# A change to a kernel

A Trainium2 kernel in raw Bass. Each change is traced through the code before it is run; then its result is given, and at the end why.

## The inputs

From the reference program:

~~~python
D_MODEL = 1024
BATCH = 1
SEQ = 512
DEPTH = 1
CHUNK = 64
MIX_WIDTH = D_MODEL
LRU_WIDTH = MIX_WIDTH // 2
ATT_WIDTH = MIX_WIDTH - LRU_WIDTH
LRU_BLOCKS = 8
LRU_BLOCK_W = LRU_WIDTH // LRU_BLOCKS
CONV_W = 4
LRU_C = 8.0
ATT_HEADS = 8
ATT_HEAD_DIM = ATT_WIDTH // ATT_HEADS
Q_BLOCK = 128
D_FF = -(-8 * D_MODEL // (3 * 256)) * 256
IN_COLS = 2 * LRU_WIDTH + 3 * ATT_WIDTH
EPS = 1e-6
GRID_W = 64
HEAD_DIM = 64
NA_HEADS = 8
NA_KH_MAX = 8
NA_KW = 16
NA_QBLK = 16
NA_BAND = 2 * NA_KW
NA_W = NA_HEADS * HEAD_DIM
GQA_HEADS = 8
GQA_KV_HEADS = 2
GQA_QBLK = 128
ROPE_THETA = 10000.0
GQA_Q_W = GQA_HEADS * HEAD_DIM
GQA_KV_W = GQA_KV_HEADS * HEAD_DIM
MEM_TOKENS = 256
MEM_HEADS = 4
MEM_HEAD_DIM = 128
MEM_W = MEM_HEADS * MEM_HEAD_DIM
N_BRANCH = 3
BRANCH_WIDTH = 512
GATE_W = N_BRANCH * D_MODEL
IN_W = 3 * NA_W + GQA_Q_W + 2 * GQA_KV_W + MEM_W + GATE_W
N_EXPERTS = 16
EC_CAPACITY_FACTOR = 2
D_FF_EXPERT = 1024
LN_EPS = 1e-5
RMS_EPS = 1e-6
NEG_INF = -1e30
def setup_inputs(seed=0):
    out = dict(first_inputs(seed))
    for name, value in second_inputs(seed + 1).items():
        if name != "x":
            out[name + "_2"] = value
    return out
def setup_inputs(seed=0):
    import zlib
    import numpy as np
    out = dict(_drawn_inputs(seed))
    spreads = {}
    factors = {'b_rg': 8.0,
     'b_ig': 8.0,
     'b_gate_2': 8.0,
     'na_rpb_2': 28.167,
     'gqa_q_gain_2': 8.0,
     'gqa_k_gain_2': 8.0,
     'ln2_b_2': 2.751}
    for name, (base, spread) in spreads.items():
        noise = np.random.default_rng([zlib.crc32(name.encode()), seed]).standard_normal(out[name].shape)
        drawn = base * np.exp(spread * noise) if base else spread * noise
        out[name] = __import__('jax').numpy.asarray(drawn.astype(out[name].dtype))
    for name, factor in factors.items():
        out[name] = (out[name] * factor).astype(out[name].dtype)
    return out
~~~

## The kernel

This version passes the check below. Parts that the changes do not touch are left out, as marked.

~~~python
from contextlib import ExitStack
import numpy as np
import concourse.bass as bass
from concourse import mybir
P = 128
S = 512
D = 1024
KT = D // P
TT = S // P
UC = 256
DFF = 2816
E = 16
CAP = 64
DFE = 1024
M = 256
QE = 4
RS = 8
ALPHA = 2.0 ** 0.25
NEG = -1e30
F32 = mybir.dt.float32
F32R = mybir.dt.float32r
U32 = mybir.dt.uint32
ALU = mybir.AluOpType
ACT = mybir.ActivationFunctionType
AX = mybir.AxisListType.X
C_ID, C_LT, C_NEG, C_NAM, C_ONE, C_TC = 0, 128, 256, 384, 480, 608
C_EPS6, C_EPS5, C_COS, C_SIN, C_IOTA = 612, 613, 614, 742, 870
C_N1 = C_IOTA
C_N = C_IOTA + S
V_GMIX, V_GFFN, V_CW, V_CB, V_BRG, V_BIG, V_LAM, V_GLRU, V_GATT, V_BG, V_GQ = 0, 8, 16, 32, 36, 40, 44, 48, 52, 56, 80
V_N = 80 + 128
class Step:
    def __init__(self, kind, counts, after=None, kw=None, dst=None, src=None,
                 u=None, w=None, c0=0, K=KT, mode=None, evac=None, nt=S, row0=0, who=(), r0=0,
                 dh=None, dl=None, nf=0, T=TT, k0=0, cols=UC, scale=None, perm=False, f32=False, const=1.0, n0=0,
                 d=0, grow=None, rows=None,
                 att=None, h=0, half=0, n=0, hs=(), qt=(), nkt=(), a=None):
        self.kind, self.counts, self.after, self.kw, self.dst, self.src = kind, counts, after, kw, dst, src
# ... lines 39 to 43 left out
        self.k0, self.cols = k0, cols
        self.att, self.h, self.half, self.n, self.qt, self.nkt, self.a = att, h, half, n, qt, nkt, a
        self.hs = hs
        self.c = self.o = None
def number(plan):
    at = {}
    for st in plan:
        st.at = dict(at)
        for s, n in st.counts.items():
            at[s] = at.get(s, 0) + n
        st.end = dict(at)
    return at
def build(nc, x, w_in, w_out, w_ffn_in, w_ffn_out, mem, w_in2, w_memkv, w_branch, w_out2, w_router,
# ... lines 57 to 59 left out
    def at(name, kb, shape, dt=F32):
        return nc.alloc_sbuf_tensor_at(name, shape, dt, offset=base + int(kb * 1024), align_bytes=32)
    def sem(name):
        return ctx.enter_context(nc.semaphore(name))
    XH = at("XH", 0, [P, KT, S], F32R)
    XL = at("XL", 16, [P, KT, S], F32R)
    YSQ = at("YSQ", 24, [P, 4, S])
    X2T = at("X2T", 0, [P, KT, S])
    WH = at("WH", 32, [P, 2, KT * UC], F32R)
    WL = at("WL", 48, [P, 2, KT * UC], F32R)
    AH = at("AH", 64, [P, KT, S], F32R)
    AL = at("AL", 80, [P, KT, S], F32R)
    XN = at("XN", 64, [P, TT, D])
    MH = at("MH", 144.5, [P, KT, M], F32R)
    ML = at("ML", 152.5, [P, KT, M], F32R)
    LX = at("LX", 64, [P, 4, 3 + S])
    LTH = at("LTH", 64, [P, 4, S])
    LG = at("LG", 72.25, [P, 4, S])
    LC = at("LC", 80.5, [P, 4, S])
    LI = at("LI", 88.5, [P, 4, S])
    YL_ = at("YL_", 80.5, [P, 4, S])
    SE = at("SE", 64, [P, 2, 2, S])
    SK = at("SK", 72, [P, 2, 2, S])
    SC = at("SC", 92, [P, 2, S + 1])
    RBC = at("RBC", 88.5, [P, S])
    MSK = at("MSK", 205.5, [P, S])
    YH2 = at("YH2", 64, [P, 4, S], F32R)
    YL2 = at("YL2", 80, [P, 4, S], F32R)
    TMP = at("TMP", 189.5, [P, 4, S])
    VN = at("VN", 72, [P, TT, 512])
    GQT = at("GQT", 88, [P, TT, 512])
    R0 = 96.5
    LR = at("LR", R0 + 40, [P, 4, S])
    MEMT = at("MEMT", R0 + 40, [P, 2, D])
    RAW = at("RAW", R0, [P, 2, KT * UC])
    RING = at("RING", R0, [P, RS, 2048])
    ONCE = {n: at(f"ONCE{n}", kb, [P, 2048]) for n, kb in ((6, 36), (7, 44), (10, 197.5), (11, 181.5), (12, 189.5))}
    QT = at("QT", R0 + 16, [P, 4, S])
    KTT = at("KTT", R0 + 24, [P, 4, S])
    VT = at("VT", R0 + 32, [P, TT, 512])
    YT = at("YT", R0 + 40, [P, TT, 512])
    FG = at("FG", R0 + 16, [P, 2, S])
    FP = at("FP", R0 + 20, [P, 2, S])
    VB = at("VB", R0 + 32, [P, 4, 2, 512])
    QG = at("QG", R0 + 16, [P, 4, S])
    KG = at("KG", R0 + 24, [P, 2, S])
    QM = at("QM", R0 + 32, [P, 4, S])
    RT = at("RT", R0 + 48, [P, 3, 640])
    GFIN = at("GFIN", R0 + 16, [P, D])
    LNR = at("LNR", 64, [P, 2, D])
    GT = at("GT", 72, [P, 2, 2, S])
    MG = at("MG", R0 + 48, [P, KT, S])
    X = at("X", 160.5, [P, TT, D])
    B48 = at("B48", 160.5, [P, 8, 8, 48])
    CST = at("CST", 176.5, [P, C_N1])
    VEC = at("VEC", 180, [P, V_N])
    ST = at("ST", 181, [P, 128])
    MKT = at("MKT", 181.5, [P, 4, M])
    MV = at("MV", 185.5, [P, 2, 512])
    PB = at("PB", 189.5, [P, 2, 2, S])
    SN = PB[:, :, :, M:]
    PT = at("PT", 197.5, [P, 4, 256])
    KVT = at("KVT", 201.5, [P, TT, 256])
    BD = at("BD", 201.5, [P, 2, 4, P])
    YH3 = at("YH3", 160.5, [P, 4, S], F32R)
    YL3 = at("YL3", 168.5, [P, 4, S], F32R)
    IDB = at("IDB", 0, [P, E * CAP])
    OHT = at("OHT", 4, [P, TT, QE * CAP], F32R)
    XS = at("XS", 8, [P, KT, QE, CAP])
    SS = at("SS", 24, [P, 2, S], F32R)
    HT = at("HT", 28, [P, 2, KT, CAP])
    GUS = at("GUS", 36, [CAP, 4 * 512])
    LOH = at("LOH", 44, [CAP, 4 * 512])
    SG = at("SG", 52, [CAP, DFE])
    YHM = at("YHM", 56, [P, 2, D], F32R)
    YLM = at("YLM", 197.5, [P, 2, D], F32R)
    IOTA = at("IOTA", 205.5, [P, S])
    GCOL = at("GCOL", 180.8125, [P, E])
    ICOL = at("ICOL", 180.875, [P, E])
    LN2R = at("LN2R", 0, [P, 2, D])
    AF = at("AF", 56, [E, S])
    VAL = at("VAL", 58, [E, 2 * CAP])
    IDX = at("IDX", 58.5, [E, 2 * CAP])
    IDU = at("IDU", 59, [E, CAP], U32)
    WR = at("WR", 60, [P, KT, E])
    LGT = at("LGT", 61, [P, TT, E])
    X2H = at("X2H", 64, [P, TT, D], F32R)
    X2L = at("X2L", 80, [P, TT, D], F32R)
    ps = [ctx.enter_context(nc.psum_tensor(f"bank{i}", [P, 512], F32)) for i in range(8)]
    LIN, SB, TR, PV = ps[0:3], ps[3:5], ps[5:7], ps[7]
    TXB = [TR[0], TR[1], SB[0], SB[1]]
    ident = CST[:, C_ID:C_ID + P]
    ones = CST[:, C_ONE:C_ONE + P]
    def vec(c, n=1):
        return VEC[:, c:c + n]
    raw_in = [sem(f"raw_in{i}") for i in range(2)]
    names = """w_hi w_lo res evA evD act_hi act_lo tx_ps tx_hi tx_lo ms sd rc nrm conv gmm sig
               lexp lgl lt lm2 lsq lin lrec ysq yn yhi ylo qk mx e_ab msk p tr ptA ptD pv o rope rxn rope_p
               ms_hi ms_lo saved band x2h x2l xal lgp lgs afp af top ixp icc rcp pn ohi""".split()
    names.extend(["rms_q", "rsd_q"])
    s = {n: sem(n) for n in names}
    x_in = [sem(f"x_in{t}") for t in range(TT)]
    consts_in, mem_in, rows_in, b48_in, xre_in, out_in, bd_in, bd0, moe_in = (
        sem(n) for n in "consts_in mem_in rows_in b48_in xre_in out_in bd_in bd0 moe_in".split())
    xd = nc.dram_tensor("x_saved", (S, D), F32, kind="Internal").ap().rearrange("(t p) d -> p t d", p=P)
    win_rpb = nc.dram_tensor("win_rpb", (16, 120, 48), F32, kind="Internal").ap()
    win_in = sem("win_in")
    rows2_in = sem("rows2_in")
    wr_in = sem("wr_in")
    def wait(e, name, values, less=0):
        v = values.get(name, 0) - less
        if v > 0:
            e.wait_ge(s[name], v)
    plan = []
    units, results, txs = [], [], []
    narrow = []
    lin_of, prev_of = [], []
    def add(kind, counts, **kw):
        st = Step(kind, counts, **kw)
        plan.append(st)
        return st
    def unit(w, c0, K, mode, evac, dst=None, src="x", nt=S, row0=0, k0=0, split=False, **kw):
        nres = {"F": 2, "T": nt // 256, "wide": TT}[mode]
        sh = []
        for r in range(nres):
            if evac == "ffn":
                sh.append("act" if r == 0 else "dve")
            elif evac in ("accX", "mixX", "branch"):
                sh.append("dve")
            elif evac in ("gate", "naq", "scaled"):
                sh.append("act")
            else:
                sh.append("act" if (r + len(units)) % 2 else "dve")
        counts = dict(w_hi=1, w_lo=1, res=nres, evA=sh.count("act"), evD=sh.count("dve"))
        if evac == "ffn":
            counts.update(act_hi=1, act_lo=1)
        if split:
            counts.update(res=1, evA=int(sh[0] == "act"), evD=int(sh[0] == "dve"))
        st = add("unit", counts, u=len(units), w=w, c0=c0, K=K, mode=mode, evac=evac, dst=dst, src=src,
                 nt=nt, row0=row0, who=sh, r0=len(results), k0=k0, cols=512 if mode == "wide" else UC, kw=kw)
        units.append(st)
        take_banks(st)
        st.now = (0,) if split else range(nres)
        return st
    def rest(st):
        more = add("rest", dict(res=1, evA=int(st.who[1] == "act"), evD=int(st.who[1] == "dve")), a=st)
        more.now = (1,)
        return more
    def in_two(*args, **kw):
        made = []
        return [lambda: made.append(unit(*args, split=True, **kw)), lambda: rest(made[0])]
    def take_banks(st):
        for r in range(len(st.who)):
            b = (len(results) if not lin_of else lin_of[-1] + 1) % (2 if narrow else 3)
            prev_of.append(max((i for i, c in enumerate(lin_of) if c == b), default=None))
            lin_of.append(b)
            results.append((st, r))
    def tx(src, dh, dl, nf, T, scale=None, perm=False, f32=False, const=1.0, **kw):
        st = add("tx", dict(tx_ps=nf, tx_hi=nf, tx_lo=0 if f32 else nf), src=src, dh=dh, dl=dl, nf=nf,
                 T=T, scale=scale, perm=perm, f32=f32, const=const, n0=len(txs), kw=kw)
        txs.extend([st] * nf)
        return st
    def rms(src, dst, d, grow=None, **kw):
        return add("rms", dict(sd=1, rc=1, nrm=TT), src=src, dst=dst, d=d, grow=grow, kw=kw)
    atts = []
    def attention(kind, heads, halves, fill, after):
        n = heads * halves
        mine = []
        narrow.append(True)
        def s_step(i):
            h, half = divmod(i, halves)
            if kind == "stick":
                half = halves - 1 - half
            a = add("S", dict(qk=2), att=kind, h=h, half=half, n=len(atts), after=after(i), r0=len(results))
            a.counts.update(dict(e_ab=2) if kind == "stick" else dict(mx=2))
            if kind != "mem":
                a.hs, a.qt = [2 * h, 2 * h + 1], [half, half]
            else:
                a.hs, a.qt = [h, h], [2 * half, 2 * half + 1]
            a.nkt = [half + 1] * 2 if kind == "stick" else [4, 4] if kind == "gqa" else [2, 2]
            mine.append(a)
            atts.append(a)
        def w_step(i):
            add("W", dict(p=2), a=mine[i])
        def x_step(i):
            add("X", dict(p=2), a=mine[i])
        def n_step(i):
            mine[i].norm = add("N", dict(rcp=1, pn=1), a=mine[i])
        def fill_step(i):
            for f in fill.get(i, ()):
                f()
        def t_step(i):
            add("T", dict(tr=1), a=mine[i])
        def c_step(i):
            mine[i].c = add("C", dict(ptA=1, ptD=int(mine[i].nkt[1] > 2)), a=mine[i])
        def o_step(i):
            mine[i].o = add("O", dict(pv=1, o=1, ohi=int(kind != "stick")), a=mine[i])
        turn = (((s_step, 0), (w_step, 0), (t_step, 1), (c_step, 1), (o_step, 2), (fill_step, 0)) if kind == "stick" else
                ((s_step, 0), (t_step, 2), (c_step, 2), (x_step, 0), (n_step, 1), (fill_step, 0), (o_step, 2)))
        for i in range(n + max(lag for _, lag in turn)):
            for f, lag in turn:
                if f is fill_step or 0 <= i - lag < n:
                    f(i - lag)
        narrow.clear()
        return mine[-1].o
    win, win2 = w_in[0], w_in2[0]
    def memk(j):
        return lambda: unit(w_memkv[0], UC * j, KT, "F", "copy", dst=lambda r: MKT[:, 2 * j + r, :], src="m", nt=M)
    def memv(j):
        return lambda: unit(w_memkv[0], 512 + UC * j, KT, "T", "copy", dst=lambda r: MV[:, :, UC * j:UC * j + UC],
                            src="m", nt=M)
    rms(X, XN, D, ready=x_in)
    tx(XN, XH, XL, KT, TT, scale=V_GMIX, feeds="x")
    for j in range(2):
        unit(win, UC * j, KT, "F", "copy", dst=lambda r, j=j: LX[:, 2 * j + r, 3:])
        if j == 0:
            tx(MEMT, MH, ML, KT, 2, landed=(mem_in, 16))
    lxu = plan[-1]
    conv = add("conv", dict(conv=1), after=lxu)
    for j in range(2):
        unit(win, 512 + UC * j, KT, "F", "copy", dst=lambda r, j=j: LG[:, 2 * j + r, :])
    lgu = plan[-1]
    add("lgate", dict(gmm=8, sig=8), after=lgu)
    def queries(j):
        return unit(win, 1024 + UC * j, KT, "F", "scaled", dst=lambda r: QT[:, 2 * j + r, :], scale=0.125)
    def keys(j):
        return unit(win, 1536 + UC * j, KT, "F", "copy", dst=lambda r: KTT[:, 2 * j + r, :])
    def vals(j):
        return unit(win, 2048 + UC * j, KT, "T", "copy", dst=lambda r: VT[:, 2 * r:2 * r + 2, UC * j:UC * j + UC])
    qkv = []
    queries(0)
    add("ldecay", dict(lexp=1, lgl=1, lt=1, lm2=1), after=lgu)
    keys(0)
    add("lroot", dict(lsq=2, lin=1), after=lgu)
    add("lscan", dict(lrec=1), after=lgu)
    qkv.append(vals(0))
    add("sigset", {})
    def norm_sum():
        st = add("lnorm", dict(res=1, evA=1, yn=1), after=qkv[1], who=["act"], r0=len(results))
        take_banks(st)
    def out_half(j, h):
        return unit(w_out[0], 512 * j, 4, "wide", "accX", src=("xl", "xa")[h], row0=512 * h)
    fill = {0: [lambda: queries(1)], 2: [lambda: keys(1)], 4: [lambda: qkv.append(vals(1))],
            6: [lambda: add("lsquare", dict(ysq=1), after=qkv[1])], 7: [norm_sum],
            9: [lambda: add("lsplit", dict(yhi=4, ylo=4), after=qkv[1])], 10: [memk(0)], 12: [memk(1)],
            14: [lambda: out_half(0, 0)]}
    last = attention("stick", 4, 4, fill, lambda i: qkv[i // 8])
    rms(YT, YT, 512, after=last)
    out_half(1, 0)
    tx(YT, XH[:, 4:8], XL[:, 4:8], 4, TT, scale=V_GATT, feeds="xa")
    for j in range(2):
        out_half(j, 1)
    rms(X, XN, D, after=plan[-1])
    memv(0)()
    tx(XN, XH, XL, KT, TT, scale=V_GFFN, feeds="x")
    for f0, nf in ((0, 8), (8, 8), (16, 6)):
        for f in range(f0, f0 + nf):
            unit(w_ffn_in[0], P * f, KT, "F", "ffn", f=f - f0)
        for k0 in (0, 4):
            for j in range(2):
                unit(w_ffn_out[0], 512 * j, min(4, nf - k0), "wide", "accX", src="a", k0=k0, row0=P * (f0 + k0))
    fin = rms(X, X, D, grow=GFIN, after=plan[-1])
    mem_last = memv(1)()
    save = add("save", dict(saved=16))
    txx = tx(X, XH, XL, KT, TT, norm=fin)
    def naq(j):
        return (win2, UC * j, KT, "F", "naq"), dict(dst=lambda r: QT[:, 2 * j + r, :])
    def nak(j):
        return (win2, 512 + UC * j, KT, "F", "copy"), dict(dst=lambda r: KTT[:, 2 * j + r, :])
    def nav(j):
        return (win2, 1024 + UC * j, KT, "T", "copy"), dict(dst=lambda r: VN[:, 2 * r:2 * r + 2, UC * j:UC * j + UC])
    def gqm(j):
        return (win2, 2304 + UC * j, KT, "F", "scaled"), dict(dst=lambda r: QM[:, 2 * j + r, :], scale=float(P) ** -0.5)
    def gate_home(g, j):
        return MG[:, 2 * j:2 * j + 2, :] if g == 0 else GT[:, j % 2, :, :]
    def gate(g, j):
        return (win2, 2816 + D * g + UC * j, KT, "F", "gate"), dict(g=g, j=j)
    def branch(g, j):
        return (w_branch[0, g], UC * j, 4, "F", "branch"), dict(src=f"y{g}", g=g, j=j)
    def whole(part):
        args, kw = part
        return unit(*args, **kw)
    def pieces_of(*parts):
        return [f for args, kw in parts for f in in_two(*args, **kw)]
    bands = []
    def na_band():
        bands.append(add("band", dict(band=16 * 16), half=len(bands)))
    for j in range(2):
        unit(win2, 1536 + UC * j, KT, "T", "copy", dst=lambda r, j=j: GQT[:, 2 * r:2 * r + 2, UC * j:UC * j + UC])
    kvu = unit(win2, 2048, KT, "T", "copy", dst=lambda r: KVT[:, 2 * r:2 * r + 2, :])
    def rope_tile(t):
        add("rope", dict(rope=1, rxn=1, rope_p=1), half=t, after=kvu)
    rope_tile(0)
    whole(naq(0))
    rope_tile(1)
    whole(nak(0))
    rope_tile(2)
    whole(nav(0))
    na_band()
    rope_tile(3)
    whole(naq(1))
    small = pieces_of(nav(1), nak(1), *(gate(0, j) for j in range(4)))
    slots = (0, 1, 2, 3, 5, 6, 8, 9, 11, 12, 14, 15)
    fill = {i: [f] for i, f in zip(slots, small)}
    fill[1].append(na_band)
    na_last = attention("na", 4, 4, fill, lambda i: bands[i // 8])
    tx(GQT, QG, None, 4, TT, f32=True, const=0.125, loose=True)
    tx(KVT, KG, None, 2, TT, f32=True, twice=True, loose=True)
    gq = plan[-1]
    whole(gqm(0))
    small = pieces_of(gqm(1), *(branch(0, j) for j in range(4)), gate(1, 0), gate(1, 1))
    gl = attention("gqa", 4, 4, {i: [f] for i, f in enumerate(small)}, lambda i: gq)
    b0_last = units[-1]
    small = pieces_of(branch(1, 0), branch(1, 1), gate(1, 2), branch(1, 2), gate(1, 3), branch(1, 3), gate(2, 0),
                      gate(2, 1))
    ml = attention("mem", 4, 2, {i: small[2 * i:2 * i + 2] for i in range(8)}, lambda i: gl)
    for f, j in ((branch, 0), (branch, 1), (gate, 2), (branch, 2), (gate, 3), (branch, 3)):
        whole(f(2, j))
        if f is branch and j == 0:
            add("reload", {})
    y_done = (na_last, gl, ml)
    add("msplit", dict(ms_hi=KT, ms_lo=KT), after=plan[-1])
    for k0 in (0, 4):
        for j in range(2):
            unit(w_out2[0], 512 * j, 4, "wide", "accX" if k0 else "mixX", k0=k0, row0=P * k0)
    last_mix = plan[-1]
    ln1 = add("ln", dict(ms=1, sd=1, rc=1, nrm=TT), rows=LNR, after=plan[-1])
    tx2 = tx(X, X2T, None, KT, TT, f32=True, norm=ln1)
    router = add("router", dict(lgp=1, xal=TT))
    total = number(plan)
    res_shares = []
    a = d = 0
    for st, r in results:
        a += st.who[r] == "act"
        d += st.who[r] == "dve"
        res_shares.append((a, d))
    tx_free = []
    h = l = 0
    for st in txs:
        h += 1
        l += not st.f32
        tx_free.append((h, l))
    SRC = {"x": (XH, XL), "xl": (XH[:, 0:4], XL[:, 0:4]), "xa": (XH[:, 4:8], XL[:, 4:8]), "m": (MH, ML), "a": (AH, AL), "y0": (YH2, YL2), "y1": (YH3, YL3),
           "y2": (YH2, YL2)}
    def bank_free(e, st, n):
        if prev_of[n] is not None:
            evacuated(e, prev_of[n])
        if lin_of[n]:
            wait(e, "e_ab", st.at)
        if lin_of[n] == 2:
            wait(e, "mx", st.at)
            wait(e, "p", st.at)
    class Chain:
        def __init__(self, e, name):
            self.e, self.s, self.n = e, sem(name), 0
        def link(self, ins):
            ins.then_inc(self.s, 1)
            self.n += 1
            self.e.wait_ge(self.s, self.n)
        def sign(self, ins):
            ins.then_inc(self.s, 1)
            self.n += 1
            return self.n
        def need(self, value):
            self.e.wait_ge(self.s, value)
    def pieces(a, b):
        bank = TR[b][:, :].rearrange("p (k q) -> p k q", k=2)
        if a.nkt[0] >= 2 * b + 2:
            return [(PT[:, 2 * b:2 * b + 2, :], bank)]
        return [(PT[:, 2 * b, :], bank[:, 0, :])]
    score_banks, score_prev = [], []
    for a in atts:
        turn = [3, 4, 2]
        for j in range(2):
            b = turn[(2 * a.n + j) % len(turn)]
            score_prev.append(max((i for i, c in enumerate(score_banks) if c == b), default=None))
            score_banks.append(b)
    def score_bank(a, j):
        return ps[score_banks[2 * a.n + j]]
    def evacuated(e, n):
        a, d = res_shares[n]
        if a:
            e.wait_ge(s["evA"], a)
        if d:
            e.wait_ge(s["evD"], d)
    def score_bank_free(e, a, j):
# ... lines 446 to 450 left out
        if q is not None:
            b = atts[q // 2]
            name = {"stick": "e_ab", "na": "mx"}.get(b.att)
            if name:
                e.wait_ge(s[name], b.at.get(name, 0) + q % 2 + 1)
            else:
                e.wait_ge(s["p"], q + 1)
    def shaped(st, bank):
        if st.mode == "F":
            return bank[:, :st.nt]
        if st.mode == "wide":
            return bank[:, :]
        return bank[:, :].rearrange("p (t c) -> p t c", t=2)
    def features(a):
        hi, lo = (YH3, YL3) if a.att == "gqa" else (YH2, YL2)
        if a.att == "mem":
            q = slice(2 * a.half * P, 2 * a.half * P + 2 * P)
            return PV[:, 0:2 * P], hi[:, a.h, q], lo[:, a.h, q]
        if a.att == "gqa":
            q = slice(a.half * P, a.half * P + P)
            return PV[:, 0:P], hi[:, a.h, q], lo[:, a.h, q]
        hi, lo = (v[:, a.h, :].rearrange("p (r b c) -> p b c r", r=8, b=4)[:, a.half] for v in (hi, lo))
        return PV[:, 0:P].rearrange("p (c r) -> p c r", c=16), hi, lo
    def rope_views():
        return (RT[:, 0, :].rearrange("p (h c) -> p h c", h=10),
                RT[:, 1, :].rearrange("p (i h c) -> p i h c", i=2, h=10),
                RT[:, 2, :].rearrange("p (i h c) -> p i h c", i=2, h=10))
    def rotate(engine, link, t, two, i, factors, op):
        xn = rope_views()[0]
        for n, col in enumerate(factors):
            f = CST[:, col + 32 * t:col + 32 * t + 32].unsqueeze(1).to_broadcast([P, 10, 32])
            ins = engine.tensor_tensor(two[:, n], xn[:, :, n::2], f, ALU.mult)
        link(ins)
        q = GQT[:, t, :].rearrange("p (h c) -> p h c", h=8)
        engine.tensor_tensor(q[:, :, i::2], two[:, 0, 0:8], two[:, 1, 0:8], op)
        kk = KVT[:, t, 0:128].rearrange("p (h c) -> p h c", h=2)
        return engine.tensor_tensor(kk[:, :, i::2], two[:, 0, 8:10], two[:, 1, 8:10], op)
    def tokens_first(st, f, bank, dst):
        t, g = divmod(f, 2)
        return bank.rearrange("p (f c) -> p f c", c=P), dst[:, 4 * g:4 * g + 4, t * P:t * P + P]
    def layer_norm_act(act, end):
        wait(act, "ms", end)
        nc.scalar.activation(ST[:, 4:8], ST[:, 97:105:2], ACT.Sqrt,
                             bias=CST[:, C_EPS5:C_EPS5 + 1]).then_inc(s["sd"], 1)
    def layer_norm_stats(link, tiles):
        V = nc.vector
        for t in tiles:
            V.bn_stats(ST[:, 48 + 12 * t:54 + 12 * t], X[:, t, 0:512])
            link(V.bn_stats(ST[:, 54 + 12 * t:60 + 12 * t], X[:, t, 512:1024]))
    def layer_norm_dve(dve, link, end, rows_, landed, value, tiles=range(TT)):
        V = nc.vector
# ... lines 502 to 516 left out
    QUADS, CH, NX = E // QE, 24, len(ONCE)
# ... lines 518 to 522 left out
    GU = [LIN[0], LIN[1], LIN[2], PV]
    XG = [SB[0], SB[1], GU[2], GU[3]]
    YB = [SB, TR]
    HB = TR[0]
    gu_v = w_gu[0].rearrange("e (k p) f -> p (e k) f", p=P)
    dn_v = w_down[0].rearrange("e (i k p) d -> p (e i) k d", k=2, p=P)
    def quads(e, body):
        body(0, True, False)
        with e.Fori(1, QUADS - 1) as p:
            body(p, False, False)
        body(QUADS - 1, False, True)
    def place(n, first):
        if first and n in ONCE:
            return None
        return ringed.index(n) if first and n < NX + RS else n - NX
    def weight_slot(n, first):
        r = place(n, first)
        return ONCE[n][:, :] if r is None else RING[:, r % RS, :]
# ... lines 541 to 543 left out
        def load(p, n, first):
            i, c = divmod(n, CH)
            slot = weight_slot(n, first)
            landed = once_in[n] if place(n, first) is None else ring_in[place(n, first) % RS]
            if c < 16:
                row = (QE * p + 2 * i + c // 8) * 8 + c % 8
                src = gu_v[:, bass.ds(row, 1), :].rearrange("p a f -> p (a f)")
                sp.dma_start(slot, src).then_inc(landed, 16)
            else:
                row = (QE * p + 2 * i + (c - 16) // 4) * 4 + c % 4
                src = dn_v[:, bass.ds(row, 1), :, :].rearrange("p a k d -> p (a k) d")
                sp.dma_start(slot.rearrange("p (k d) -> p k d", k=2), src).then_inc(landed, 16)
        def body(p, first, last):
            if first:
                for n in ringed:
                    load(p, n, first)
                wait(sp, "res", total)
                sp.dma_start(WR[:, :, :], w_router[0].rearrange("(k p) e -> p k e", p=P)).then_inc(wr_in, 16)
                for n in ONCE:
                    load(p, n, first)
            for n in range(NX + RS if first else 0, 2 * CH):
                sp.wait_ge(used, ringed[n - NX - RS] + 1 if first and n < NX + 2 * RS else 2 * CH * p + n - RS + 1)
                load(p, n, first)
# ... lines 567 to 571 left out
    def experts_pool(pool):
        pool.wait_ge(gth, 4 * QUADS)
        for i in range(2):
            pool.dma_start(LN2R[:, i, :], rows[3 + i].partition_broadcast(P)).then_inc(rows2_in, 16)
    def experts_act(act, chain):
        A = nc.scalar.activation
        wait(act, "nrm", total)
        for t in range(TT):
            A(X2H[:, t, :], X[:, t, :], ACT.Copy).then_inc(s["x2h"], 1)
        wait(act, "pv", total)
        act.dma_start(IOTA[:, :], consts[:, C_IOTA:C_IOTA + S]).then_inc(moe_in, 16)
        act.wait_ge(s["lgs"], 1)
        A(LGT[:, :, :], LGT[:, :, :], ACT.Exp).then_inc(s["afp"], 1)
        act.wait_ge(s["icc"], 1)
        def outputs(x, e):
            for h in range(2):
                A(YHM[:, e, 512 * h:512 * h + 512], YB[e][h][:, :], ACT.Copy,
                  scale=GCOL[:, bass.ds(x, 1)]).then_inc(yh, 1)
# ... lines 590 to 623 left out
    def experts_dve(dve, chain):
        V, link = nc.vector, chain.link
        dve.wait_ge(s["lgp"], 1)
        lg = PV[:, 0:TT * E].rearrange("p (t e) -> p t e", e=E)
        link(V.tensor_reduce(ST[:, 0:4], lg, AX, ALU.max))
        V.tensor_tensor(LGT[:, :, :], lg, ST[:, 0:4].unsqueeze(2).to_broadcast([P, TT, E]),
                        ALU.subtract).then_inc(s["lgs"], 1)
        dve.wait_ge(s["afp"], 1)
        link(V.tensor_reduce(ST[:, 4:8], LGT[:, :, :], AX, ALU.add))
        link(V.reciprocal(ST[:, 8:12], ST[:, 4:8]))
        V.tensor_tensor(LGT[:, :, :], LGT[:, :, :], ST[:, 8:12].unsqueeze(2).to_broadcast([P, TT, E]),
                        ALU.mult).then_inc(s["af"], 1)
        dve.wait_ge(s["ixp"], 1)
        link(V.tensor_copy(AF[:, :], SB[0][0:E, :]))
        for i in range(CAP // 8):
# ... lines 639 to 643 left out
        V.tensor_copy(IDX[:, 0:CAP], IDU[:, :])
        V.tensor_copy(IDX[:, CAP:2 * CAP], IDU[:, :]).then_inc(s["top"], 1)
        dve.wait_ge(s["ixp"], 2)
        V.tensor_copy(GCOL[:, :], SB[1][:, 0:E])
        V.tensor_copy(ICOL[:, :], SB[1][:, E:2 * E])
        for h in range(2):
            ins = V.tensor_copy(IDB[:, 512 * h:512 * h + 512], LIN[h][:, :])
        ins.then_inc(s["icc"], 1)
        dve.wait_ge(s["icc"], 1)
        wait(dve, "xal", total)
        def outputs(x, e):
            for h in range(2):
                dve.wait_ge(yh, 2 * x + h + 1)
                c = slice(512 * h, 512 * h + 512)
                V.scalar_tensor_tensor(YLM[:, e, c], YB[e][h][:, :], GCOL[:, bass.ds(x, 1)],
                                       YHM[:, e, c].bitcast(F32), ALU.mult, ALU.subtract).then_inc(yl, 1)
        def one_hot_tokens(p):
            for t in range(TT):
                ins = V.tensor_scalar(OHT[:, t, :], IDB[:, bass.ds(p * QE * CAP, QE * CAP)],
                                      CST[:, C_TC + t:C_TC + t + 1], None, ALU.is_equal)
            ins.then_inc(oht, 1)
        def accumulate(g, k):
            dve.wait_ge(sct, 8 * g + k + 1)
            xs = X[:, k // 2, 512 * (k % 2):512 * (k % 2) + 512]
            V.tensor_tensor(xs, TR[k % 2][:, :], xs, ALU.add).then_inc(acc, 1)
# ... lines 669 to 705 left out
    def affinities(t):
        nc.tensor.wait_ge(s["tx_hi"], tx2.at["tx_hi"] + 2 * t + 2)
        for k in range(KT):
            ins = nc.tensor.matmul(PV[:, E * t:E * t + E], X2T[:, k, t * P:t * P + P], WR[:, k, :],
                                   start=k == 0, stop=k == KT - 1)
        if t == TT - 1:
            ins.then_inc(s["lgp"], 1)
    def experts_pe(pe):
        T = nc.tensor
        for name in ("o", "evA", "evD", "p", "ptA", "ptD"):
            wait(pe, name, total)
        affinities(TT - 1)
        pe.wait_ge(s["af"], 1)
        for t in range(TT):
            ins = T.transpose(SB[0][0:E, t * P:t * P + P], LGT[:, t, :], ident)
        ins.then_inc(s["ixp"], 1)
        pe.wait_ge(s["top"], 1)
        T.transpose(SB[1][:, 0:E], VAL[:, :], ident[0:E, 0:E])
        T.transpose(SB[1][:, E:2 * E], IDX[:, :], ident[0:E, 0:E])
        for e in range(E):
            ins = T.matmul(LIN[e // 8][:, (e % 8) * CAP:(e % 8 + 1) * CAP],
                           ident[0:E, e:e + 1].to_broadcast([E, P]), IDX[:, 0:CAP], start=True, stop=True)
        ins.then_inc(s["ixp"], 1)
        pe.wait_ge(s["icc"], 1)
        pe.wait_ge(s["x2l"], TT)
        def gather(p):
            pe.wait_ge(oht, p + 1)
            for d in range(KT):
                o = XG[d // 2][:, d % 2 * 256:d % 2 * 256 + 256]
                for t in range(TT):
                    T.matmul(o, X2H[:, t, d * P:d * P + P], OHT[:, t, :], start=t == 0, stop=False)
                    ins = T.matmul(o, X2L[:, t, d * P:d * P + P], OHT[:, t, :], start=False, stop=t == TT - 1)
                if d % 2:
                    ins.then_inc(gth, 1)
        def scatter(g, k, experts):
            t, c = slice(k // 2 * P, k // 2 * P + P), slice(512 * (k % 2), 512 * (k % 2) + 512)
            if k == 0:
                pe.wait_ge(yh, 2 * experts)
                pe.wait_ge(yl, 2 * experts)
                pe.wait_ge(ssr, g + 1)
            if k >= 2:
                pe.wait_ge(acc, 8 * g + k - 1)
            for e in range(2):
                T.matmul(TR[k % 2][:, :], SS[:, e, t], YHM[:, e, c], start=e == 0, stop=False)
                ins = T.matmul(TR[k % 2][:, :], SS[:, e, t], YLM[:, e, c], start=False, stop=e == 1)
            ins.then_inc(sct, 1)
# ... lines 752 to 814 left out
        for st in plan:
# ... lines 816 to 834 left out
    def _(pool):
# ... lines 836 to 844 left out
        for st in plan:
# ... lines 846 to 848 left out
            elif st.kind == "save":
                wait(pool, "nrm", st.at)
                pool.dma_start(xd, X[:, :, :]).then_inc(s["saved"], 16)
            elif st.kind == "reload":
                wait(pool, "res", st.at)
# ... lines 854 to 859 left out
            elif st is ln1:
                wait(pool, "ms_lo", st.at)
                for i in range(2):
                    pool.dma_start(LNR[:, i, :], rows[1 + i].partition_broadcast(P)).then_inc(rows_in, 16)
            elif st is router:
                for t in range(TT):
                    pool.wait_ge(s["x2h"], t + 1)
                    nc.gpsimd.tensor_tensor(X2L[:, t, :], X[:, t, :], X2H[:, t, :].bitcast(F32),
                                            ALU.subtract).then_inc(s["x2l"], 1)
                wait(pool, "tx_hi", st.at)
                pool.wait_ge(s["x2l"], TT)
                for t in range(TT):
                    nc.gpsimd.tensor_scalar(X[:, t, :], X[:, t, :], ALPHA, 1.0, ALU.mult,
                                            ALU.mult).then_inc(s["xal"], 1)
                experts_pool(pool)
            elif st is txx:
                wait(pool, "saved", st.at)
                wait(pool, "tx_lo", st.end)
                pool.wait_ge(win_in, 16 * 16)
# ... lines 879 to 881 left out
            elif st.kind == "N":
                a, c = st.a, 24 + 2 * (st.a.n % 2)
                pool.wait_ge(s["rcp"], st.end["rcp"])
                for j in range(2):
                    pb = PB[:, a.n % 2, j, :a.nkt[j] * P]
                    ins = nc.gpsimd.tensor_scalar(pb, pb, ST[:, c + j:c + j + 1], 1.0, ALU.mult, ALU.mult)
                ins.then_inc(s["pn"], 1)
    @block.scalar
    def _(act):
        chain = Chain(act, "act_chain")
        link = chain.link
        A = nc.scalar.activation
# ... lines 894 to 897 left out
        def split_hi(u):
            if u >= len(units):
                return
            n = units[u].K * units[u].cols
            act.wait_ge(raw_in[u % 2], 32 * (u // 2 + 1))
            if u >= 2:
                act.wait_ge(s["res"], units[u - 1].r0)
            A(WH[:, u % 2, :n], RAW[:, u % 2, :n], ACT.Copy).then_inc(s["w_hi"], 1)
# ... lines 906 to 934 left out
        def pre_scores(a):
            n = a.n
            if n == 0:
                act.wait_ge(s["lrec"], 1)
            for j in range(2):
                nk = a.nkt[j] * P
                if n >= 2:
                    act.wait_ge(s["p"], 2 * n + j - 3)
                act.wait_ge(s["qk"], 2 * n + j + 1)
                A(SK[:, n % 2, j, :nk], score_bank(a, j)[:, :nk], ACT.Sigmoid, scale=-1.0)
                A(SE[:, n % 2, j, :nk], score_bank(a, j)[:, :nk], ACT.Sigmoid).then_inc(s["e_ab"], 1)
        def exponentials(a):
            n = a.n
            if n >= 2:
                act.wait_ge(s["tr"], n - 1)
                wait(act, "rcp", a.at, 1)
            for j in range(2):
                nk = a.nkt[j] * P
                act.wait_ge(s["mx"], a.at.get("mx", 0) + j + 1)
                c = 2 * (n % 2) + j
                src = SN[:, n % 2, j, :] if a.att == "na" else score_bank(a, j)[:, :nk]
                A(PB[:, n % 2, j, :nk], src, ACT.Exp, bias=ST[:, 16 + c:17 + c],
                  accum_out=ST[:, 20 + c:21 + c]).then_inc(s["p"], 1)
        for st in plan:
# ... lines 959 to 992 left out
            elif k == "lgate":
                for c in range(4):
                    for w, dst in enumerate((LR, LI)):
                        act.wait_ge(s["gmm"], 2 * c + w + 1)
                        A(dst[:, c, :], (SB, TR)[c % 2][w][:, :], ACT.Sigmoid,
# ... lines 998 to 1001 left out
                link(A(ST[:, 36:40], vec(V_LAM, 4), ACT.Relu, scale=-1.0))
                A(ST[:, 32:36], ST[:, 32:36], ACT.Ln, bias=one).then_inc(s["lexp"], 1)
                act.wait_ge(s["lgl"], 1)
                act.wait_ge(s["sig"], 8)
                act.wait_ge(s["conv"], 1)
                for c in range(4):
                    A(LTH[:, c, :], LR[:, c, :], ACT.Tanh, scale=ST[:, 40 + c:41 + c])
                for c in range(4):
                    ins = A(LR[:, c, :], LR[:, c, :], ACT.Exp, scale=ST[:, 44 + c:45 + c])
                ins.then_inc(s["lt"], 1)
            elif k == "lroot":
                A(LG[:, :, :], LG[:, :, :], ACT.Gelu_apprx_tanh).then_inc(s["lsq"], 1)
                act.wait_ge(s["lm2"], 1)
                A(LTH[:, :, :], LTH[:, :, :], ACT.Sqrt).then_inc(s["lsq"], 1)
            elif k == "lsquare":
                act.wait_ge(s["lrec"], 1)
                wait(act, "res", st.after.end)
                A(YSQ[:, :, :], YL_[:, :, :], ACT.Square).then_inc(s["ysq"], 1)
            elif k == "lnorm":
                act.wait_ge(s["res"], st.r0 + 1)
                A(RBC[:, :], LIN[lin_of[st.r0]][:, :], ACT.Sqrt, scale=1.0 / 512, bias=eps6).then_inc(s["evA"], 1)
                act.preload_act_table_set("sigmoid_and_others")
            elif k == "lsplit":
                act.wait_ge(s["yn"], 1)
                for c in range(4):
                    A(XH[:, c, :], YL_[:, c, :], ACT.Copy, scale=vec(V_GLRU + c)).then_inc(s["yhi"], 1)
            elif k == "rope":
                act.wait_ge(s["rms_q"], st.half + 1)
                A(ST[:, 114:124], ST[:, 104:114], ACT.Sqrt, bias=eps6).then_inc(s["rsd_q"], 1)
            elif k == "band":
                wait(act, "evA", st.at)
                wait(act, "evD", st.at)
                cols = slice(256 * st.half, 256 * st.half + 256)
                for cb, bs in enumerate((0, 8, 24, 32)):
                    for b in range(2):
                        for a in range(2):
                            act.dma_start(VB[(2 * b + a) * 32:(2 * b + a) * 32 + 32, cb, :, cols],
                                          VN[a * 64 + bs:a * 64 + bs + 32, b::2, cols]).then_inc(s["band"], 16)
            elif k == "sigset":
                act.preload_act_table_set("sigmoid_and_others")
            elif k == "S" and st.att == "stick":
                pre_scores(st)
            elif k == "X":
                exponentials(st.a)
            elif k == "C":
                act.wait_ge(s["tr"], st.a.n + 1)
                if st.a.n:
                    act.wait_ge(s["pv"], st.a.n)
                for o, i in pieces(st.a, 0):
                    ins = A(o, i, ACT.Copy)
                ins.then_inc(s["ptA"], 1)
            elif k == "O" and st.a.att != "stick":
                src, hi, _ = features(st.a)
                act.wait_ge(s["pv"], st.a.n + 1)
                if st.a.att == "mem":
                    wait(act, "res", b0_last.end)
                A(hi, src, ACT.Copy).then_inc(s["ohi"], 1)
            elif k == "msplit":
                wait(act, "evD", st.at)
                wait(act, "res", st.at)
                for f in range(KT):
                    A(XH[:, f, :], MG[:, f, :], ACT.Copy, scale=0.5).then_inc(s["ms_hi"], 1)
        experts_act(act, chain)
    @block.vector
    def _(dve):
        chain = Chain(dve, "dve_chain")
        link = chain.link
        V = nc.vector
        dve.wait_ge(consts_in, 32)
        def split_lo(u):
            if u >= len(units):
                return
            n = units[u].K * units[u].cols
            dve.wait_ge(s["w_hi"], u + 1)
            V.tensor_tensor(WL[:, u % 2, :n], RAW[:, u % 2, :n], WH[:, u % 2, :n].bitcast(F32),
                            ALU.subtract).then_inc(s["w_lo"], 1)
        def evacuate(st, now):
            for r in now.now:
# ... lines 1080 to 1084 left out
                if st.evac in ("accX", "mixX"):
                    xs = X[:, r, st.c0:st.c0 + st.cols]
                if st.evac == "ffn":
                    f = st.kw["f"]
# ... lines 1089 to 1135 left out
        def maxima(a):
            n, v = a.n, [0, 0]
            for i in range(0 if a.att == "na" else 2, 3):
                for j in range(2):
                    c = 2 * (n % 2) + j
# ... lines 1141 to 1160 left out
        def output(a):
            n = a.n
            if a.att == "stick":
                dve.wait_ge(s["pv"], n + 1)
                V.tensor_copy(YT[:, a.qt[0], 64 * a.hs[0]:64 * a.hs[0] + P].rearrange("p (j c) -> p j c", j=2),
                              PV[:, 0:2 * P].rearrange("p (j c) -> p j c", j=2)[:, :, :64]).then_inc(s["o"], 1)
                return
            src, hi, lo = features(a)
            dve.wait_ge(s["ohi"], a.o.end["ohi"])
            V.tensor_tensor(lo, src, hi.bitcast(F32), ALU.subtract).then_inc(s["o"], 1)
        def reciprocals(st):
            n = st.a.n
            c = 2 * (n % 2)
            dve.wait_ge(s["p"], 2 * n + 2)
            wait(dve, "pn", st.at, 1)
            V.reciprocal(ST[:, 24 + c:26 + c], ST[:, 20 + c:22 + c]).then_inc(s["rcp"], 1)
        def rope(st):
            H = 10
            xn, t12, _ = rope_views()
            wait(dve, "evA", st.after.end)
            wait(dve, "evD", st.after.end)
            t = st.half
            if t:
# ... lines 1184 to 1202 left out
        for st in plan:
# ... lines 1204 to 1244 left out
            elif k == "conv":
                wait(dve, "evA", st.after.end)
                wait(dve, "evD", st.after.end)
                V.tensor_scalar(vec(V_BG, 24), vec(V_BG, 24), 0.5, None, ALU.mult)
                link(V.memset(LX[:, :, 0:3], 0.0))
# ... lines 1250 to 1303 left out
            elif k == "msplit":
                for f in range(KT):
                    wait(dve, "ms_hi", st.at, -f - 1)
                    V.scalar_tensor_tensor(XL[:, f, :], MG[:, f, :], 0.5, XH[:, f, :].bitcast(F32),
                                           ALU.mult, ALU.subtract).then_inc(s["ms_lo"], 1)
        experts_dve(dve, chain)
    @block.tensor
    def _(pe):
        T = nc.tensor
        pe.wait_ge(consts_in, 32)
        def product(st, now):
# ... lines 1315 to 1330 left out
            if step_by is None:
                wait(pe, "tx_lo", st.at)
                wait(pe, "ms_lo", st.at)
            else:
                wait(pe, "tx_lo", fresh.at)
                wait(pe, "ms_lo", fresh.at)
            waited = set()
            def tile_there(k):
                if step_by and k not in waited and k >= step_by[2]:
                    waited.add(k)
                    pe.wait_ge(step_by[0], step_by[1] + k - step_by[2])
# ... lines 1342 to 1371 left out
        def banks_idle(st):
            for name in ("ptA", "ptD", "tx_hi", "tx_lo", "sig"):
                wait(pe, name, st.at)
        def qk(a, j):
# ... lines 1376 to 1379 left out
            if a.att == "stick":
                return QT[b:b + 64, h2, qc], KTT[b:b + 64, h2, 0:a.nkt[j] * P]
            if a.att == "na":
                bs = (0, 8, 24, 32)[a.qt[j]]
                return QT[b:b + 64, h2, qc], KTT[b:b + 64, h2, :].rearrange("p (r c) -> p r c", r=8)[:, :, bs:bs + 32]
            if a.att == "gqa":
                return QG[b:b + 64, h2, qc], KG[b:b + 64, h // 4, :]
            return QM[:, h, qc], MKT[:, h, :]
        def scores(a, j):
            q, kk = qk(a, j)
            o = score_bank(a, j)[:, 0:a.nkt[j] * P]
            if a.att == "na":
                o = o.rearrange("p (r c) -> p r c", r=8)
            score_bank_free(pe, a, j)
            T.matmul(o, q, kk, start=True, stop=True).then_inc(s["qk"], 1)
        def values(a, j, kt):
            h = a.hs[j]
            if a.att == "stick":
                return VT[:, kt, 64 * h:64 * h + 64]
            if a.att == "na":
                return VB[:, a.qt[j], kt, 64 * h:64 * h + 64]
            if a.att == "gqa":
                return KVT[:, kt, 128 + 64 * (h // 4):192 + 64 * (h // 4)]
            return MV[:, kt, P * h:P * h + P]
        for st in plan:
# ... lines 1405 to 1409 left out
            elif k == "tx":
# ... lines 1411 to 1419 left out
                for f in range(st.nf):
# ... lines 1421 to 1432 left out
                        ins.then_inc(s["tx_ps"], 1)
                        if st is tx2 and g == 1 and t:
                            pe.wait_ge(wr_in, 16)
                            wait(pe, "o", total)
                            affinities(t - 1)
                        continue
                    for t in range(st.T):
                        q = slice(t * P, t * P + P)
                        if "twice" in st.kw:
                            for half in (TXB[n % 4][0:64, q], TXB[n % 4][64:P, q]):
                                ins = T.matmul(half, st.src[:, t, f * 64:f * 64 + 64], ident, start=True, stop=True)
                            continue
                        ins = T.transpose(TXB[n % 4][:, q], st.src[:, t, f * P:f * P + P], ident)
                    ins.then_inc(s["tx_ps"], 1)
            elif k == "lgate":
                pe.wait_ge(bd_in, 64)
                pe.wait_ge(s["conv"], 1)
                banks_idle(st)
                for c in range(4):
                    for w in range(2):
                        if c >= 2:
                            pe.wait_ge(s["sig"], 2 * (c - 2) + w + 1)
                        T.matmul((SB, TR)[c % 2][w][:, :], BD[:, w, c, :], LC[:, c, :],
                                 start=True, stop=True).then_inc(s["gmm"], 1)
            elif k == "lnorm":
                pe.wait_ge(s["ysq"], 1)
                bank_free(pe, st, st.r0)
                for c in range(4):
                    ins = T.matmul(LIN[lin_of[st.r0]][:, :], ones, YSQ[:, c, :], start=c == 0, stop=c == 3)
                ins.then_inc(s["res"], 1)
            elif k == "S":
                wait(pe, "evA", st.after.end)
                wait(pe, "evD", st.after.end)
                wait(pe, "band", st.after.end)
                wait(pe, "tx_hi", st.after.end)
                for name in ("sig", "tx_hi", "tx_lo"):
                    wait(pe, name, st.at)
                scores(st, 0)
                scores(st, 1)
            elif k == "T":
                pe.wait_ge(s["p"], 2 * st.a.n + 2)
                if st.a.att != "stick":
                    pe.wait_ge(s["pn"], st.a.norm.end["pn"])
                banks_idle(st)
                for j in range(2):
                    for kt in range(st.a.nkt[j]):
                        c = (kt % 2) * 256 + j * P
                        ins = T.transpose(TR[kt // 2][:, c:c + P], PB[:, st.a.n % 2, j, kt * P:kt * P + P], ident)
                ins.then_inc(s["tr"], 1)
            elif k == "O":
                a = st.a
                wait(pe, "ptA", a.c.end)
                wait(pe, "ptD", a.c.end)
                wait(pe, "o", st.at)
                for kt in range(a.nkt[0] if a.att != "stick" else 0):
                    first, last = kt == 0, kt == a.nkt[0] - 1
                    if a.att == "mem":
                        ins = T.matmul(PV[:, 0:2 * P], values(a, 0, kt), PT[:, kt, 0:2 * P], start=first, stop=last)
                        continue
                    for j in range(2):
                        ins = T.matmul(PV[64 * j:64 * j + 64, 0:P], values(a, j, kt), PT[:, kt, j * P:j * P + P],
                                       start=first, stop=last)
                for j in range(2 if a.att == "stick" else 0):
                    for kt in range(a.nkt[j]):
                        ins = T.matmul(PV[:, j * P:j * P + 64], PT[:, kt, j * P:j * P + P], values(a, j, kt),
                                       start=kt == 0, stop=kt == a.nkt[j] - 1)
                ins.then_inc(s["pv"], 1)
        experts_pe(pe)
    ctx.close()
def _constants():
    c = np.zeros((P, C_N), np.float32)
    row, col = np.arange(P)[:, None], np.arange(P)[None, :]
    c[:, C_ID:C_ID + P] = row == col
    c[:, C_LT:C_LT + P] = col < row
    c[:, C_NEG:C_NEG + P] = np.where(col < row, 0.0, NEG)
    for i, (cb, bs) in enumerate(((0, 0), (1, 8), (3, 32))):
        q = cb * 16 + np.arange(P)[:, None] // 8
        start = np.clip(q - 8, 0, 48)
        k = bs + np.arange(32)[None, :]
        c[:, C_NAM + 32 * i:C_NAM + 32 * i + 32] = np.where((k >= start) & (k < start + 16), 0.0, NEG)
    c[:, C_ONE:C_ONE + P] = 1.0
    c[:, C_TC:C_TC + 4] = np.arange(P)[:, None] + P * np.arange(4)[None, :]
    c[:, C_EPS6], c[:, C_EPS5] = 1e-6, 1e-5
    t = np.arange(S)
    inv = np.float32(10000.0) ** (-np.arange(0, 32, 2, dtype=np.float32) / np.float32(32))
# ... lines 1518 to 1522 left out
def kernel(**inputs):
    import concourse.bacc as _bacc
    from concourse.bass_utils import run_bass_kernel_spmd as _run
    a = {k: np.ascontiguousarray(v) for k, v in inputs.items()}
    def cols(v):
        return v.reshape(-1, P).T
    conv = a["conv_w"][0].reshape(4, 4, P).transpose(2, 1, 0).reshape(P, 16)
    vecs = np.concatenate(
        [cols(a["norm_mix"]), cols(a["norm_ffn"]), conv, cols(a["conv_b"]), cols(a["b_rg"]), cols(a["b_ig"]),
         cols(a["lru_lambda"]), cols(a["norm_lru_out"]), cols(a["norm_att_out"]), cols(a["b_gate_2"]),
         np.tile(a["gqa_q_gain_2"], (P, 1)), np.tile(a["gqa_k_gain_2"], (P, 1))], axis=1)
    rows = np.concatenate([a["norm_final"][None], a["ln1_g_2"], a["ln1_b_2"], a["ln2_g_2"], a["ln2_b_2"]])
# ... lines 1535 to 1542 left out
    args = {k: nc.dram_tensor(k, v.shape, F32, kind="ExternalInput").ap() for k, v in arrays.items()}
    args["out"] = nc.dram_tensor("out", (1, S, D), F32, kind="ExternalOutput").ap()
# ... lines 1545 to 1547 left out
~~~

## The check

Each version is built for the chip and then run in the instruction-level simulator with its race detector on. The run must end, and the outputs must be finite and agree with the reference within bounds. A version can fail by a data race, a semaphore race, a deadlock, NaN or inf, wrong values, a read of memory that it has not written, or a refusal by the build. The simulator fills memory that was never written with NaN and refuses most reads of bytes that still belong to an earlier tile.

## Change 1, to the kernel above

~~~diff
--- before.py
+++ after.py
@@ -343,7 +343,7 @@
         return [f for args, kw in parts for f in in_two(*args, **kw)]
     bands = []
     def na_band():
-        bands.append(add("band", dict(band=16 * 16), half=len(bands)))
+        bands.append(add("band", dict(band=16 * 4), half=len(bands) // 4, h=len(bands) % 4))
     for j in range(2):
         unit(win2, 1536 + UC * j, KT, "T", "copy", dst=lambda r, j=j: GQT[:, 2 * r:2 * r + 2, UC * j:UC * j + UC])
     kvu = unit(win2, 2048, KT, "T", "copy", dst=lambda r: KVT[:, 2 * r:2 * r + 2, :])
@@ -357,12 +357,16 @@
     whole(nav(0))
     na_band()
     rope_tile(3)
+    na_band()
     whole(naq(1))
+    na_band()
+    na_band()
     small = pieces_of(nav(1), nak(1), *(gate(0, j) for j in range(4)))
     slots = (0, 1, 2, 3, 5, 6, 8, 9, 11, 12, 14, 15)
     fill = {i: [f] for i, f in zip(slots, small)}
-    fill[1].append(na_band)
-    na_last = attention("na", 4, 4, fill, lambda i: bands[i // 8])
+    for i in range(1, 5):
+        fill.setdefault(i, []).append(na_band)
+    na_last = attention("na", 4, 4, fill, lambda i: bands[4 * (i // 8) + 3])
     tx(GQT, QG, None, 4, TT, f32=True, const=0.125, loose=True)
     tx(KVT, KG, None, 2, TT, f32=True, twice=True, loose=True)
     gq = plan[-1]
@@ -1032,11 +1036,11 @@
                 wait(act, "evA", st.at)
                 wait(act, "evD", st.at)
                 cols = slice(256 * st.half, 256 * st.half + 256)
-                for cb, bs in enumerate((0, 8, 24, 32)):
-                    for b in range(2):
-                        for a in range(2):
-                            act.dma_start(VB[(2 * b + a) * 32:(2 * b + a) * 32 + 32, cb, :, cols],
-                                          VN[a * 64 + bs:a * 64 + bs + 32, b::2, cols]).then_inc(s["band"], 16)
+                bs = (0, 8, 24, 32)[st.h]
+                for b in range(2):
+                    for a in range(2):
+                        act.dma_start(VB[(2 * b + a) * 32:(2 * b + a) * 32 + 32, st.h, :, cols],
+                                      VN[a * 64 + bs:a * 64 + bs + 32, b::2, cols]).then_inc(s["band"], 16)
             elif k == "sigset":
                 act.preload_act_table_set("sigmoid_and_others")
             elif k == "S" and st.att == "stick":
@@ -1463,7 +1467,6 @@
             elif k == "S":
                 wait(pe, "evA", st.after.end)
                 wait(pe, "evD", st.after.end)
-                wait(pe, "band", st.after.end)
                 wait(pe, "tx_hi", st.after.end)
                 for name in ("sig", "tx_hi", "tx_lo"):
                     wait(pe, name, st.at)
@@ -1481,6 +1484,7 @@
                 ins.then_inc(s["tr"], 1)
             elif k == "O":
                 a = st.a
+                wait(pe, "band", a.after.end)
                 wait(pe, "ptA", a.c.end)
                 wait(pe, "ptD", a.c.end)
                 wait(pe, "o", st.at)
~~~

### Trace

1. Hunks in order.
 - `na_band`: `band=16 * 16` becomes `band=16 * 4`, `half=len(bands) // 4`, `h=len(bands) % 4`. It touches the counts of semaphore `band` and the plan.
 - Plan: band steps stand after `whole(nav(0))`, after `rope_tile(3)`, and twice after `whole(naq(1))`. Four more sit in fills 1 to 4. `after` becomes `bands[4 * (i // 8) + 3]`.
 - Scalar `band`: one `cb` = `st.h` per step, four DMAs from `VN` to `VB`.
 - Tensor `S`: `wait(pe, "band", st.after.end)` is removed.
 - Tensor `O`: `wait(pe, "band", a.after.end)` is added.

2. Counts. Each step issues b=0,1 and a=0,1, which is 4 DMAs of 16, so 64 = `16 * 4`. Bands 0 to 3 end at 64, 128, 192, 256 and bands 4 to 7 at 320, 384, 448, 512. The old totals were 256 and 512. `Step` takes `h` and `half` as keywords, so the constructor call is legal. The line that stores them prints `self.h, self.half`.

3. Indices. Band 0 has half 0, h 0, bs 0; band 3 has h 3, bs 32; band 4 has half 1, h 0; band 7 has half 1, h 3. The destination is `VB[32q:32q+32, h, :, cols]`, 32 partitions by 2 by 256, and the source is `VN[a*64+bs : +32, b::2, cols]`, 32 by 2 by 256. For a=1, bs=32 the rows are 96 to 127, in bounds. All 16 pieces per half are covered as before.

4. Does `bands[7]` exist when s_step(8) asks for it? `fill` holds slot 1 = [rest of nav(1), na_band], slots 2 and 3 = [nak(1) piece, na_band], slot 4 = [na_band]. At i=4 the eighth is made, so s_step(8) finds it. For i below 8, `bands[3]` exists before attention starts. Closed.

5. Are the `VN` sources ready? Bands 0 to 3 wait `evA` and `evD` at their plan positions, after nav(0), which fills columns 0 to 255. Band 4 follows the rest of nav(1), so its `st.at` includes both evacuations of columns 256 to 511. Closed by `wait(act, "evA", st.at)` and its `evD` partner.

6. Are `QT` and `KTT` ready for S? For i=0..7, `bands[3].end` covers naq(0), nak(0) and also naq(1). For i=8 on, `bands[7].end` covers nak(1), whose pieces are at slots 2 and 3. The scores read no `VB`, so removing the wait from S leaves no unprotected read in S itself. The query lines of `qk` are partly left out, but the change does not touch them.

7. Who else relied on the removed wait? In the earlier order PE met `band >= 256` at S(0). nav(1)'s first product comes in fill 0, after S(0) in PE's program order. The scalar queue issues the second half's DMAs only after nav(1)'s `evA`/`evD`, which need those products. So no DMA of the second half could be issued until the first 256 had arrived, and 256 could only mean the first sixteen DMAs.

8. The order now, with turn (s 0, t 2, c 2, x 0, n 1, fill 0, o 2):
 - i=0: S0, X0, nav(1) first piece.
 - i=1: S1, X1, N0, nav(1) rest, band 4.
 - i=2: S2, T0, C0, X2, N1, nak(1) first piece, band 5, O0.
 O0 waits `band >= 256`. By then band 4 (4 DMAs) and band 5 (4 DMAs) precede it in the plan, and the scalar engine does not wait for O0 to issue them.

9. Question: does something else force bands 0 to 3 to land before band 4 issues? Band 4's printed waits are `evA` and `evD` only. Those come from nav(1)'s products, and the visible PE S and `bank_free` lines name evA, evD, e_ab, mx, p, sig, tx_hi, tx_lo, none of them `band`. The exponentials wait `tr`, `rcp`, `mx` and the na scores come from `QT` and `KTT`. `product`, `evacuate`, `maxima` and the body of `score_bank_free` are partly left out. Their printed parts show no `band` wait, and before this change none was needed there.

10. Could queue order supply it? All these DMAs issue from the scalar engine. The Trainium skill's page on DMA: Bandwidth & Descriptors says completion is not FIFO per issuing engine, and that two DMAs in flight sharing a semaphore can fill each other's count. Each 32-partition DMA is spread over several SDMA engines that finish independently.
 Example: bands 0 to 2 have landed for 192, band 3 has landed three of its four DMAs for 240, and the last 16 come partly from band 3's fourth DMA and partly from the engines of band 4's first DMA that finish early. The value is 256 with part of the last piece of `VB[96:128, 3]` absent. O0 passes.

11. What follows for data? O0 reads `values` = `VB[:, a.qt[j], kt, ...]`. s_step(3) has half 3, so O3 reads `VB[:, 3]`. O0 reads cb 0, written by band 0, also unordered by a count that later DMAs can fill. The wait of 256 serves O0 to O7 and is ambiguous in each. The same missing order therefore also exposes `VB` columns 0 to 255. The semaphore fault is met at the wait, before the read.

12. The second half. O8 to O15 wait `bands[7].end` = 512, the total of all 32 DMAs. No other increment exists, so that wait is exact. The gqa and mem O steps also use 512, and stick has no band count, so `wait` emits nothing.

13. Reuse of memory. `QM` shares the start of `VB` (128.5 KiB). gqm(0)'s product comes on PE after the last na O, and its evacuation follows that product. `GT` shares 72 KiB with `VN`; gate(1,·) comes in gqa and mem fills, after O15 has waited 512. Closed.

14. Deadlock? Bands 5 and 6 make the scalar engine wait on evacuations of nak(1) pieces placed earlier in the plan. Bands 1 to 3 wait on rope and naq(1) predecessors. Every engine walks the same plan, and O's new wait names DMAs issued earlier in it. The left-out weight-split lines are not judged. No cycle appears.

15. Weighing. Counts, indices and readiness close. The fault is the `band >= 256` wait at O0 to O7: band 4 onwards can be in flight with bands 0 to 3 on one semaphore, and the deleted S wait was what kept them apart. It holds structurally, whatever the transfer times, so a race detector should flag it. The `VB` data race is its consequence and ranks second; wrong values would need an unlucky timing. The forecast is a semaphore race.

Verdict before the run: it fails with a semaphore race (chance of passing: 8 in 100).

### Result

The version failed with a semaphore race.

~~~text
SemaphoreRace: PE (I-10031) waits for semaphore $146 band >= 256, which can be met by Activation (I-1959) (incremented it to 16), Activation (I-1960) (incremented it to 32), Activation (I-1961) (incremented it to 48), Activation (I-1962) (incremented it to 64), Activation (I-1967) (incremented it to 80), Activation (I-1968) (incremented it to 96), Activation (I-1969) (incremented it to 112), Activation (I-1970) (incremented it to 128), Activation (I-1980) (incremented it to 144), Activation (I-1981) (incremented it to 160), Activation (I-1982) (incremented it to 176), Activation (I-1983) (incremented it to 192), Activation (I-1986) (incremented it to 208), Activation (I-1987) (incremented it to 224), Activation (I-1988) (incremented it to 240), Activation (I-1989) (incremented it to 256) and also by Activation (I-1967) (incremented it to 80), Activation (I-1968) (incremented it to 96), A
~~~

## Trying a fix

Step 10 found it: `band >= 256` in the tensor `O` branch, met by bands 0 to 3 and, before the message is cut, also by I-1967 onward. A repair must order band 4's increments after those 256; one scalar wait does so and keeps the shared totals.

~~~diff
--- before.py
+++ after.py
@@ -1037,4 +1037,6 @@
                 wait(act, "evD", st.at)
                 cols = slice(256 * st.half, 256 * st.half + 256)
+                if st.half and not st.h:
+                    wait(act, "band", st.at)
                 bs = (0, 8, 24, 32)[st.h]
                 for b in range(2):
~~~

At band 4 `st.at` holds 256, so the scalar engine issues second-half DMAs only after the first sixteen have landed. Their increments then follow everything that `O0` to `O7` count, and 512 stays the exact total. The awaited DMAs are already issued and do not depend on `O0`, so no cycle arises. `S`, now without a wait on `band`, keeps its change. The remaining risk is a data race, hidden until now, in lines left out. Chance of passing: 88 in 100.

The patched version passed the check.

The run confirms that the added wait orders band 4's increments after the 256 that `O0` to `O7` count; the patched version was not run on a chip. The fault is cured, with more order than needed: the halves write disjoint `VB` columns, yet the scalar queue now stops at band 4 until the first half has landed. That gives up overlap between the halves, which the first kernel did not have either. The word "must" in the try is too strong: a semaphore of its own for the second half would also end the fault, without that stop. No other printed `band` wait needs mending.

## Why change 1 failed

The rule is in the Trainium skill's page on DMA: Bandwidth & Descriptors: DMAs in flight on one semaphore can fill each other's count. An uncounted increment is safe if it is ordered after the wait, or after the increments that the wait counts. The `S` wait, ahead of nav(1)'s products, gave that order before the change. A chip could read stale `VB`; not run.

The trace in hindsight. The forecast was right, by the real cause. Steps 7, 8 and 10 decided it.

Step 14 is false at "Bands 1 to 3 wait on rope and naq(1) predecessors". The lines of a band step wait only for `evA` and `evD`, which rope does not count; rope holds these bands back through the scalar queue, where the step of `rope_tile(3)` waits for `rms_q`. Band 1 stands before `whole(naq(1))`, so its own two waits ask for no more than those of band 0; of these three, only bands 2 and 3 include naq(1).

Step 9 leaned on left-out lines of `product`, `evacuate`, `maxima` and `score_bank_free`. The message settles that nothing in them orders the halves: its second list starts at I-1967, without the four increments before it, so it can reach 256 only with increments of the second half. The `VB` race of step 11 follows from the same missing order and does not show in the patched version.

To carry over. When a semaphore wait for a batch of DMAs is moved or the batch is cut up, check every increment of that semaphore that the wait does not count; a partial total is exact only if each of them is ordered after the wait or after the increments that the wait counts.
